# A change to a kernel

A Trainium2 kernel in raw Bass. Each change is traced through the code before it is run; then its result is given, and at the end why.

## The inputs

From the reference program:

~~~python
D_MODEL = 1024
BATCH = 1
SEQ = 256
DEPTH = 2
LRU_WIDTH = D_MODEL // 2
LRU_HEADS = 8
LRU_HEAD_DIM = LRU_WIDTH // LRU_HEADS
CONV_WIDTH = 4
LRU_C = 8.0
RWKV_WIDTH = D_MODEL // 2
RWKV_HEAD_DIM = 64
RWKV_HEADS = RWKV_WIDTH // RWKV_HEAD_DIM
DECAY_LORA = 64
AAA_LORA = 64
GATE_LORA = 128
RWKV_IN = 3 * RWKV_WIDTH + DECAY_LORA + AAA_LORA + GATE_LORA
EVEN_IN = 2 * LRU_WIDTH + RWKV_IN
GN_EPS = 64e-5
DIFF_HEAD_DIM = 64
DIFF_HEADS = D_MODEL // (2 * DIFF_HEAD_DIM)
DIFF_V_DIM = 2 * DIFF_HEAD_DIM
QKV_DIM = 2 * DIFF_HEADS * 2 * DIFF_HEAD_DIM + DIFF_HEADS * DIFF_V_DIM
ROPE_DIM = DIFF_HEAD_DIM // 4
ROPE_THETA = 500000.0
Q_BLOCK = 128
FFN_DIM = 2816
N_EXPERTS = 8
TOP_K = 2
EXPERT_DIM = 3584
RMS_EPS = 1e-6
F32 = jnp.float32
GRID_W = 64
CTX_LEN = 256
QBLK = 128
ROPE_THETA_2 = 10000.0
EPS = 1e-6
POOL_GROUPS = 4
POOL_CH = 64
POOL_DIM = POOL_GROUPS * POOL_CH
POOL_WINDOWS = (2, 4, 8, 16)
HEAD_DIM = 64
GQA_HEADS = 12
GQA_KV_HEADS = 4
MLA_HEADS = 8
MLA_V = 64
def setup_inputs(seed=0):
    out = dict(first_inputs(seed))
    for name, value in second_inputs(seed + 1).items():
        if name != "x":
            out[name + "_2"] = value
    return out
def setup_inputs(seed=0):
    import zlib
    import numpy as np
    out = dict(_drawn_inputs(seed))
    spreads = {}
    factors = {'e_gate_a_b': 8.0,
     'e_gate_x_b': 8.0,
     'e_k_k': 4.963,
     'e_k_a': 2.825,
     'e_gn_w': 3.714,
     'e_gn_b': 3.824,
     'o_k_norm': 3.162,
     'o_lambda_q1': 2.693,
     'o_subln': 3.998,
     'ctx_2': 3.295,
     'l0_ada_b_2': 4.057,
     'l0_norm_mix_2': 5.975,
     'l0_norm_ffn_2': 2.684,
     'l0_pool_scale_2': 5.824,
     'l0_q_gain_2': 8.0,
     'l0_k_gain_2': 8.0,
     'l1_ada_b_2': 4.533,
     'l1_norm_mix_2': 8.0,
     'l1_norm_ffn_2': 2.964,
     'l1_mla_q_a_gain_2': 8.0,
     'l1_mla_kv_a_gain_2': 8.0,
     'l1_mla_w_uq_2': 4.619,
     'l1_mla_q_gain_2': 8.0,
     'l1_mla_k_gain_2': 8.0,
     'l1_na_q_gain_2': 8.0,
     'l1_na_k_gain_2': 8.0,
     'l1_na_rpb_2': 40.765}
    for name, (base, spread) in spreads.items():
        noise = np.random.default_rng([zlib.crc32(name.encode()), seed]).standard_normal(out[name].shape)
        drawn = base * np.exp(spread * noise) if base else spread * noise
        out[name] = jnp.asarray(drawn.astype(out[name].dtype))
    for name, factor in factors.items():
        out[name] = (out[name] * factor).astype(out[name].dtype)
    return out
~~~

## The kernel

This version passes the check below. Parts that the changes do not touch are left out, as marked.

~~~python
import math
import numpy as np
import concourse.bass as bass
from concourse import mybir
from contextlib import ExitStack
P = 128
D = 1024
KD = D // P
T = 256
NT = T // P
F_FFN = 2816
N_EXP = 8
# ... lines 13 to 44 left out
N_STREAM = N_SLOTS_PADDED + N_EXP * NB_EXP
# ... lines 46 to 48 left out
CAP = P
MAX_VISITS = N_EXP + 3
VECS = [("e_ln_mix", 8), ("e_ln_ffn", 8), ("o_ln_mix", 8), ("o_ln_ffn", 8),
# ... lines 52 to 65 left out
CONSTS = [("ident", 128), ("headones", 128), ("ones", 128), ("mask4", 512), ("level", 6 * 128),
          ("scanmask", T), ("causal", 128), ("rope64", 2 * NT * 32), ("rope32", 2 * NT * 16),
          ("iota", 128), ("freq", 8)]
# ... lines 69 to 77 left out
def program(nc, x_in, ctx_in, pos_in, pack_in, const_in, band_in, bias_in, stream_in, out):
# ... lines 79 to 85 left out
    MUL, ADD, SUB, MAX, MIN = ALU.mult, ALU.add, ALU.subtract, ALU.max, ALU.min
    ctx = ExitStack()
    with ctx:
# ... lines 89 to 106 left out
        psum = ctx.enter_context(nc.psum_tensor("psum", [P, 8, 512], f32))
        sems = {}
        def sem(name):
            if name not in sems:
                sems[name] = ctx.enter_context(nc.semaphore(name))
            return sems[name]
# ... lines 113 to 124 left out
        def vec(name, i=0, n=1):
            o = PACK[name][0] + i
            return pack[:, o:o + n]
# ... lines 128 to 130 left out
        def cst(name):
            o, n = CONST[name]
            return const[:, o:o + n]
        ident = cst("ident")
        slot_of = [ring[:, r * SLOT:(r + 1) * SLOT] for r in range(RING)]
        x_tm = x[:, :].rearrange("p (j d) -> p j d", j=NT)
# ... lines 137 to 141 left out
        O_XN, O_HT, O_W = 0, 2048, 6144
        xn = ar(O_XN, 2048, "p (j d) -> p j d", j=NT)
        hT = ar(O_HT, 4096, "p (k t) -> p k t", k=KD)
# ... lines 145 to 165 left out
        roots, rooted = [0], [0]
        eps_col, eps_root = sm("eps_col", 1), sm("eps_root", 1)
        def inverse_root_dve(dve, ssq, width):
            n = ssq.shape[1]
            step(dve, dve.tensor_scalar(mean_sq[:, 0:n], ssq, 1.0 / width, 1e-6, MUL, ADD), "rms_in")
            rooted[0] += 1
            dve.wait_ge(sem("rms_out"), rooted[0])
# ... lines 173 to 175 left out
        def squares_act(act):
            act.activation(eps_root, eps_col, ACT.Sqrt)
            for j in range(NT):
# ... lines 179 to 181 left out
                act.activation(xn[:, j, :], x_tm[:, j, :], ACT.Square, accum_out=ss[:, j:j + 1]).then_inc(sem("x_squares"), 1)
        def tokens_root_act(act, n):
            act.wait_ge(sem("x_squares"), squares[0])
            act.activation(inv_rms[:, 0:n], ss[:, 0:n], ACT.Sqrt, scale=1.0 / D, bias=eps_col).then_inc(sem("rms_out"), 1)
        def tokens_root_dve(dve, n):
            rooted[0] += 1
            dve.wait_ge(sem("rms_out"), rooted[0])
            step(dve, dve.reciprocal(inv_rms[:, 0:n], inv_rms[:, 0:n]), "dve_step")
            return inv_rms[:, 0:n]
        def root_act(act, n):
# ... lines 192 to 198 stand in the diff
            n = NT if rstd_ctx is None else 2 * NT
            rstd = tokens_root_dve(dve, n) if rooted else inverse_root_dve(dve, ss[:, 0:n], D)
            if rstd_ctx is not None:
                step(dve, dve.tensor_copy(rstd_ctx, rstd[:, NT:2 * NT]), "dve_step")
            dve.tensor_scalar(xn[:, 0, :], src[:, 0, :], rstd[:, 0:1], None, MUL)
            step(dve, dve.tensor_scalar(xn[:, 1, :], src[:, 1, :], rstd[:, 1:2], None, MUL), "norm_xn")
            if meanwhile:
                meanwhile()
# ... lines 207 to 218 stand in the diff
        def rows_hi_act(act, k, gain, hi, name):
            for c in range(KD):
                if c % 2 == 0:
                    act.wait_ge(sem("norm_tr"), 4 * k + c // 2 + 1)
                ins = act.activation(hi[:, c, :], chunk_ps(c), ACT.Copy, scale=gain(c))
                if c % 4 == 3:
                    ins.then_inc(sem(name), 1)
        def rows_lo_dve(dve, src, gain, hi, lo, hi_name, hi0, lo_name, filler, rstd_ctx=None):
            rstd = tokens_root_dve(dve, NT if rstd_ctx is None else 2 * NT)
            dve.tensor_scalar(rows_tm[:, 0, :], src[:, 0, :], rstd[:, 0:1], None, MUL)
            step(dve, dve.tensor_scalar(rows_tm[:, 1, :], src[:, 1, :], rstd[:, 1:2], None, MUL), "norm_xn")
            if rstd_ctx is not None:
                step(dve, dve.tensor_copy(rstd_ctx, rstd[:, NT:2 * NT]), "dve_step")
            filler()
            for half in range(2):
                dve.wait_ge(sem(hi_name), hi0 + half + 1)
                for c in range(4 * half, 4 * half + 4):
                    ins = dve.scalar_tensor_tensor(lo[:, c, :], chunk_ps(c), gain(c), hi[:, c, :].bitcast(f32), MUL, SUB)
                if half or lo_name == "px_lo":
                    ins.then_inc(sem(lo_name), 1)
            dve.sem_inc(sem("norm_half"), 1)
            dve.sem_inc(sem("norm_hT"), 1)
        def ctx_squares_dve(dve):
            dve.wait_ge(sem("ctx_in"), 32)
            for j in range(NT):
                step(dve, dve.tensor_tensor_reduce(xn[:, j, :], xc_tm[:, j, :], xc_tm[:, j, :], 1.0, 0.0, MUL, ADD,
                                                   ss[:, NT + j:NT + j + 1]), "dve_step")
        def idle_pe(pe, n, bank=7):
            for _ in range(n):
                pe.matmul(psum[:, bank, :], ident, cst("mask4"), start=True, stop=True)
        def norm_pe(pe, k, xn=xn, bank=0):
            pe.wait_ge(sem("norm_xn"), k + 1)
            for c in range(KD):
                for j in range(NT):
                    ins = pe.transpose(psum[:, bank + c // 2, (c % 2) * T + j * P:(c % 2) * T + j * P + P],
                                       xn[:, j, c * P:(c + 1) * P], ident)
                if c % 2:
                    ins.then_inc(sem("norm_tr"), 1)
# ... lines 257 to 267 left out
        def place(ph, t0, b0, i, it):
            return (ph + i) % RING, it + (t0 + (ph + i) // RING), it * RING + (b0 + i)
# ... lines 270 to 286 left out
        def down_pe(pe, f, at, i, first, last, marks=False):
# ... lines 288 to 291 left out
            for j in range(tiles):
                for hf in range(2):
                    dst = psum[:, f["bank"] - 2 * tiles + 2 * j + hf, :]
                    hi, lo = [d[:, i % 4, hf * 512:(hf + 1) * 512] for d in (d_hi, d_lo)]
                    h_hi, h_lo = f["h_hi"][:, b, j * P:(j + 1) * P], f["h_lo"][:, b, j * P:(j + 1) * P]
                    pe.matmul(dst, h_hi, hi, start=first, stop=False)
# ... lines 298 to 302 left out
        def blocks_pe(pe, f, ph, t0, b0, nb, spread):
            def gu(i, it=0):
                gate_up_pe(pe, f, place(ph, t0, b0, i, it), i)
            def dn(i, it=0):
                down_pe(pe, f, place(ph, t0, b0, i, it), i, i == 0, i == nb - 1, i == nb - 1)
# ... lines 308 to 311 left out
            with pe.Fori(0, loops) as it:
# ... lines 313 to 337 left out
        def blocks_act(act, f, ph, t0, b0, nb):
            def at(i, it=0):
                return place(ph, t0, b0, i, it)
# ... lines 341 to 347 left out
            with act.Fori(0, loops) as it:
# ... lines 349 to 352 left out
        def split_dve(dve, f, at, i, first=0, end=3):
            r, turn, blk = at
            for part in range(first, end):
                o = part * D
                hi, lo = [w[:, i % 2, o:o + D] if part < 2 else d[:, i % 4, :] for w, d in ((w_hi, d_hi), (w_lo, d_lo))]
                dve.wait_ge(sem(f["name"] + "_w_hi"), blk * 3 + (part + 1))
                ins = dve.tensor_tensor(lo, slot_of[r][:, o:o + D], hi.bitcast(f32), SUB)
                if part == 1:
                    ins.then_inc(sem(f["name"] + "_w_lo"), 1)
                elif part == 2:
                    ins.then_inc(f["used"][r], 1)
# ... lines 364 to 373 left out
        def blocks_dve(dve, f, ph, t0, b0, nb, spread):
            def at(i, it=0):
                return place(ph, t0, b0, i, it)
            def stage(i, it=0):
                hidden_dve(dve, f, at(i, it), i)
                if i + 2 < nb:
                    split_dve(dve, f, at(i + 2, it), i + 2)
# ... lines 381 to 397 left out
        def ffn_act(act, k, q, name, gain=None):
# ... lines 399 to 402 left out
            else:
                act.wait_ge(sem("norm_tr"), 4 * k + 4)
# ... lines 405 to 411 left out
        def ffn_x_hi_act(act, f, cond, ready=None):
            for half in range(2):
                ks = slice(4 * half, 4 * half + 4)
                if ready:
                    act.wait_ge(sem(("norm_half", "norm_hT")[half]), ready)
                act.activation(f["x_hi"][:, ks, :], hT[:, ks, T * cond:T * cond + T], ACT.Copy).then_inc(sem("x_hi"), 1)
# ... lines 418 to 468 left out
                step(dve, dve.tensor_tensor(tmp[:, cols], src, scale_row[:, cols], MUL), "dve_step")
                src = tmp[:, cols]
            step(dve, dve.tensor_tensor(dst[:, j, cols], dst[:, j, cols], src, ADD), name)
        def add_tile_dve(dve, dst, j, src, scale_row=None, tmp=None):
            if scale_row is not None:
                step(dve, dve.tensor_tensor(tmp, src, scale_row, MUL), "dve_step")
                src = tmp
            step(dve, dve.tensor_tensor(dst[:, j, :], dst[:, j, :], src, ADD), "dve_step")
# ... lines 477 to 489 left out
        def ada_act(act):
            act.wait_ge(sem("head_in"), 32)
            act.activation(scT, vec("cond", 0, 16), ACT.Silu).then_inc(sem("ada_silu"), 1)
# ... lines 493 to 532 left out
                step(dve, dve.tensor_reduce(dst, parts_ps, AX.X, ADD), "dve_step")
            step(dve, dve.tensor_tensor(mod[l], mod[l], b, ADD), "dve_step")
# ... lines 535 to 539 left out
                    step(dve, dve.scalar_tensor_tensor(geff[:, o:o + 8], sc, 1.0, g, ADD, MUL), "dve_step")
# ... lines 541 to 614 left out
            def S(ins, name="dve_step"):
                step(dve, ins, name)
# ... lines 617 to 652 left out
            def S(ins, name="dve_step"):
                step(dve, ins, name)
# ... lines 655 to 689 left out
        def lru_act(act):
# ... lines 691 to 702 left out
            act.activation(u2, u1, ACT.Sigmoid, scale=2.0 * math.sqrt(2.0 / math.pi)).then_inc(sem("lru_act"), 1)
# ... lines 704 to 715 left out
            def S(ins, name="dve_step"):
                step(dve, ins, name)
# ... lines 718 to 759 left out
        def rwkv_in_act(act):
# ... lines 761 to 781 left out
            act.activation(t4, t4, ACT.Exp, scale=-1.0).then_inc(sem("rw_act"), 1)
# ... lines 783 to 984 left out
            def S(ins, name="dve_step"):
                step(dve, ins, name)
# ... lines 987 to 1014 left out
            def S(ins, name="dve_step"):
                step(dve, ins, name)
# ... lines 1017 to 1075 left out
            def S(ins, name="dve_step"):
                step(dve, ins, name)
# ... lines 1078 to 1161 left out
            step(dve, dve.tensor_tensor(sq, v, v, MUL), "dve_step")
            step(dve, dve.tensor_reduce(ssq, sq, AX.X, ADD), "dve_step")
            rstd = inverse_root_dve(dve, ssq, width)
            step(dve, dve.tensor_tensor(v, v, rstd.unsqueeze(2).to_broadcast([P, groups, width]), MUL), "dve_step")
            if gain is not None:
                step(dve, dve.tensor_tensor(v, v, gain.unsqueeze(1).to_broadcast([P, groups, width]), MUL), "dve_step")
        def rope_dve(dve, x1, x2, cos, sin, tmp, shape):
            a, b = tmp
            step(dve, dve.tensor_tensor(a, x1, sin, MUL), "dve_step")
            step(dve, dve.tensor_tensor(b, x2, sin, MUL), "dve_step")
            step(dve, dve.tensor_tensor(x1, x1, cos, MUL), "dve_step")
            step(dve, dve.tensor_tensor(x2, x2, cos, MUL), "dve_step")
            step(dve, dve.tensor_tensor(x1, x1, b, SUB), "dve_step")
            step(dve, dve.tensor_tensor(x2, x2, a, ADD), "dve_step")
# ... lines 1176 to 1199 left out
            def S(ins, name="dve_step"):
                step(dve, ins, name)
# ... lines 1202 to 1229 left out
        def diff_dve(dve):
            def S(ins, name="dve_step"):
                step(dve, ins, name)
# ... lines 1233 to 1235 left out
            for s in range(N_QKV):
                for i in next_pieces(qkv_split, s):
                    piece_dve(dve, qkv_split, i)
                if s in (2, 3, 5, 6):
# ... lines 1240 to 1247 left out
                    if j:
                        dve.sem_inc(sem("df_rope"), 1)
# ... lines 1250 to 1283 left out
        def diff_act(act):
# ... lines 1285 to 1292 left out
            def exps(n):
# ... lines 1294 to 1297 left out
                for i in range(2):
                    ins = act.activation(dP[:, u, i, 0:w], psum[:, b + i, 0:w], ACT.Exp, bias=d_mx[:, b + i:b + i + 1],
                                         scale=0.125, accum_out=d_rs[:, b + i:b + i + 1])
# ... lines 1301 to 1326 left out
            act.activation(hT[:, 0:4, 0:T], psum[:, 0:2, :].rearrange("p b (c t) -> p (b c) t", c=2), ACT.Copy, scale=subc)\
               .then_inc(sem("mix_fm_act"), 1)
        def diff_pe(pe):
# ... lines 1330 to 1342 left out
            def scores(n):
# ... lines 1344 to 1351 left out
                for i in range(2):
                    ins = pe.matmul(psum[:, b + i, w - P:w], ident, cst("causal"), start=False, stop=True)
# ... lines 1354 to 1388 left out
            out_proj_pe(pe, FIRST["o_out"], hT, range(NT))
        logit = sm("logit", 16)
        top = sm("top", 16)
        topf = sm("topf", 4)
# ... lines 1393 to 1395 left out
        topi = sb("topi", 16, u32)
# ... lines 1397 to 1399 left out
        pick = parts(7168, NT * CAP, "p (j s) -> p j s", j=NT)
# ... lines 1401 to 1405 left out
        gate_s, gate_t = sm("gate_s", 1), sm("gate_t", NT)
        before = ar(8960, P)
        NV = MAX_VISITS + 1
        sel, pos, wgt = [ar(9088 + 16 * i, 16, "p (e j) -> p e j", j=NT) for i in range(3)]
        vsel, vpos, vwgt = [ar(9152 + 2 * NV * i, 2 * NV) for i in range(3)]
        xe_hi, xe_lo = [parts(27648 + D * i, D, "p (k s) -> p k s", k=KD) for i in range(2)]
        AHEAD = 4
        GATHER_AT = 8
        experts = {"name": "moe", "ready": e_ready, "used": e_used, "ahead": AHEAD}
# ... lines 1415 to 1417 left out
        which = ar(10144, 24, "p (n e) -> p n e", e=N_EXP)
        which_tmp = ar(10168, 48, "p (n e) -> p n e", e=N_EXP)
# ... lines 1420 to 1424 left out
        def moe_more(eng):
            eng.wait_ge(sem("moe_plan"), 1)
            return eng.value_load(plan_i[0:1, 12:13], min_val=N_EXP - 1, max_val=MAX_VISITS - 1)
        def moe_count(eng):
            eng.wait_ge(sem("moe_plan"), 1)
            return eng.value_load(plan_i[0:1, 0:1], min_val=N_EXP, max_val=MAX_VISITS)
        def rows_hi(j, ks=slice(0, KD)):
            return row_parts[:, ks, T + j * P:T + (j + 1) * P]
        def moe_pick_rows_pe(pe, dst, k):
            for j in range(NT):
                pe.matmul(dst, rows_hi(j, k), pick[:, j, :], start=(j == 0), stop=False)
                ins = pe.matmul(dst, xn_lo[:, j, k * P:(k + 1) * P], pick[:, j, :], start=False, stop=(j == NT - 1))
            return ins
        def moe_gather_pe(pe, v):
            pe.wait_ge(sem("moe_pick"), v + 1)
            for half in range(2):
                for c in range(4):
                    k = 4 * half + c
                    ins = moe_pick_rows_pe(pe, psum[:, 6 + half, c * CAP:(c + 1) * CAP], k)
                ins.then_inc(sem("moe_gather"), 1)
        def moe_gate_up_pe(pe, at, i, wait_h=True, chunk=None, ctx_part=None):
# ... lines 1446 to 1456 left out
            if i in (2, 3):
                ins = pe.transpose(psum[:, 6 + b, 3 * P:4 * P], pick[:, i - 2, :].bitcast(f32), ident)
                if i == 2:
                    for j in range(NT):
                        ins = pe.matmul(psum[:, 6 + b, 2 * P:2 * P + 1], pick[:, j, :].bitcast(f32), gate_t[:, j:j + 1],
# ... lines 1462 to 1464 left out
            elif ctx_part is not None:
                c, j = ctx_part
                ins = pe.transpose(psum[:, 6 + b, 3 * P:4 * P], xn[:, j, c * P:(c + 1) * P], ident)
# ... lines 1468 to 1472 left out
        def moe_down_pe(pe, at, i):
# ... lines 1474 to 1479 left out
                hi, lo = [d[:, i % 4, hf * 512:(hf + 1) * 512] for d in (d_hi, d_lo)]
                pe.matmul(dst, eh_hi[:, b, :], hi, start=(i == 0), stop=False)
                pe.matmul(dst, eh_hi[:, b, :], lo, start=False, stop=False)
                ins = pe.matmul(dst, eh_lo[:, b, :], hi, start=False, stop=(i == NB_EXP - 1))
# ... lines 1484 to 1490 stand in the diff
                                    mat("router")[:, 8 * k:8 * k + 8], start=(k == 0), stop=(k == KD - 1))
            ins.then_inc(sem("moe_routed"), 1)
            def first_sum(j):
                for hf in range(2):
                    pe.matmul(psum[:, 2 * j + hf, :], ident, x_tm[:, j, hf * 512:(hf + 1) * 512],
                              start=True, stop=False)
            first_sum(0)
            pe.wait_ge(sem("moe_sel"), 1)
            pe.matmul(psum[:, 7, 0:8], before, sel[:, :, 0], start=True, stop=True)
            pe.matmul(psum[:, 7, 8:16], cst("ones"), sel[:, :, 0], start=True, stop=False)
            pe.matmul(psum[:, 7, 8:16], before, sel[:, :, 1], start=False, stop=True)
# ... lines 1502 to 1511 stand in the diff
            pe.wait_ge(sem("moe_gate"), 1)
            def visit(v, more):
                def at(i, it=0):
                    return place(0, v * G_EXP, v * NB_EXP, i, it)
                def step_pe(i, it=0, chunk=None, ctx_part=None):
                    if chunk == 0:
                        pe.wait_ge(sem("moe_pick"), v + 2)
                    if ctx_part == (0, 0):
                        pe.wait_ge(sem("ctx_xn"), 1)
                    moe_gate_up_pe(pe, at(i + 1, it), i + 1, True, chunk, ctx_part)
                    moe_transpose_pe(pe, at(i, it), i)
                    moe_down_pe(pe, at(i - 1, it), i - 1)
                flat = 15 if more else 19
                for i in range(1, flat):
                    step_pe(i, 0, chunk_at(i + 1) if more else None, None if more else ctx_part_at(i + 1))
                with pe.Fori(0, (NB_EXP - 1 - flat) // RING) as it:
                    for u in range(RING):
                        step_pe(flat + u, it)
                last = NB_EXP - 1
                moe_transpose_pe(pe, at(last), last)
                moe_down_pe(pe, at(last - 1), last - 1)
                moe_down_pe(pe, at(last), last)
                if more:
                    pe.wait_ge(sem("moe_xe"), v + 2)
                    moe_gate_up_pe(pe, at(NB_EXP), NB_EXP)
                pe.wait_ge(sem("moe_out_act"), 2 * v + 2)
                for j in range(NT):
                    for hf in range(2):
                        pe.matmul(psum[:, 2 * j + hf, :], giveT[:, j, :], oute_hi[:, hf, :], start=False, stop=False)
                pe.wait_ge(sem("moe_out_dve"), v + 1)
                for j in range(NT):
                    for hf in range(2):
                        ins = pe.matmul(psum[:, 2 * j + hf, :], giveT[:, j, :], oute_lo[hf], start=False,
                                        stop=not more)
                    if not more:
                        ins.then_inc(sem("moe_sum"), 1)
                if more:
                    moe_transpose_pe(pe, at(NB_EXP), NB_EXP)
                    moe_gate_up_pe(pe, at(NB_EXP + 1), NB_EXP + 1)
            moe_transpose_pe(pe, place(0, 0, 0, 0, 0), 0)
            with pe.Fori(0, n_more) as v:
                visit(v, True)
            visit(n_more, False)
        def moe_xe_act(act, v):
            act.wait_ge(sem("moe_gather"), 2 * v + 2)
            for dst in (xe, xe_hi):
                for c in range(4, 8):
                    ins = act.activation(dst[:, c, :], psum[:, 7, (c - 4) * CAP:(c - 3) * CAP], ACT.Copy,
                                         scale=vec("o_ln_ffn", c))
            ins.then_inc(sem("moe_xe_hi"), 1)
        def moe_silu_act(act, at, i):
            r, turn, blk = at
            act.wait_ge(sem("moe_gu"), blk + 1)
            act.activation(e_silu[:, i % 2, :], psum[:, 6 + i % 2, 0:FBLK], ACT.Silu).then_inc(sem("moe_silu"), 1)
        def moe_hi_act(act, at, i):
            r, turn, blk = at
# ... lines 1568 to 1574 stand in the diff
            split_act(act, experts, place(0, 0, 0, 0, 0), 0)
            act.wait_ge(sem("moe_top"), 1)
            act.activation(gts[:, 0:2], gts[:, 2:4], ACT.Exp).then_inc(sem("moe_exp"), 1)
            act.activation(junk[:, 0:2], cst("freq")[:, 0:2], ACT.Silu)
            n_more = moe_more(act)
            moe_xe_act(act, 0)
            split_act(act, experts, place(0, 0, 0, 1, 0), 1)
            def visit(v, more):
                def at(i, it=0):
                    return place(0, v * G_EXP, v * NB_EXP, i, it)
                def stage(i, it=0, chunk=None, ctx_part=None):
                    if ctx_part is not None:
                        c, j = ctx_part
                        act.wait_ge(sem("moe_gu"), at(i, it)[2] + 1)
                        act.activation(hT[:, c, T + j * P:T + j * P + P], psum[:, 6 + i % 2, 3 * P:4 * P], ACT.Identity,
                                       bias=mod[0][:, c, 1:2], scale=ge(0, 0, 1, c))
                    if chunk is not None:
# ... lines 1592 to 1599 stand in the diff
                flat = 18 if more else 22
                for i in range(flat):
                    stage(i, 0, chunk_at(i) if more else None, None if more else ctx_part_at(i))
                    if i == 20:
                        act.activation(l0_x[1][0], hT[:, :, T:2 * T], ACT.Copy).then_inc(sem("l0_x_hi"), 1)
                with act.Fori(0, (26 - flat) // RING) as it:
                    for u in range(RING):
                        stage(flat + u, it)
                for i in range(26, NB_EXP):
                    stage(i)
                if more:
                    act.activation(xe_hi, xe, ACT.Copy).then_inc(sem("moe_xe_hi"), 1)
                moe_hi_act(act, at(NB_EXP - 1), NB_EXP - 1)
                if more:
                    split_act(act, experts, at(NB_EXP + 1), NB_EXP + 1)
                act.wait_ge(sem("moe_dn"), v * NB_EXP + (NB_EXP + AHEAD))
                for hf in range(2):
                    act.activation(oute_hi[:, hf, :], psum[:, 4 + hf, :], ACT.Copy, scale=gate_s)\
                       .then_inc(sem("moe_out_act"), 1)
            with act.Fori(0, n_more) as v:
                visit(v, True)
# ... lines 1621 to 1642 stand in the diff
        def moe_hidden_dve(dve, at, i):
            r, turn, blk = at
            b = i % 2
            dve.wait_ge(sem("moe_silu"), blk + 1)
            if i in (2, 3):
# ... lines 1648 to 1651 left out
        def moe_lo_dve(dve, at, i):
            r, turn, blk = at
            b = i % 2
            dve.wait_ge(sem("moe_h_hi"), blk + 1)
            dve.tensor_tensor(eh_lo[:, b, :], psum[:, 6 + b, 2 * P:3 * P], eh_hi[:, b, :].bitcast(f32), SUB)\
               .then_inc(sem("moe_h"), 1)
        def moe_rows_lo_dve(dve, j):
            dve.wait_ge(sem("moe_rows_hi"), j + 1)
            hi = rows_hi(j).bitcast(f32)
            step(dve, dve.tensor_tensor(xn_lo[:, j, :].rearrange("p (k e) -> p k e", k=KD),
                                        xn[:, j, :].rearrange("p (k e) -> p k e", k=KD), hi, SUB), "dve_step")
        def moe_plan_dve(dve):
            def S(ins, name="dve_step"):
# ... lines 1665 to 1680 stand in the diff
                  "moe_sel" if j else "dve_step")
            for j in range(NT):
                S(dve.tensor_tensor(gts[:, 2 + j:3 + j], top[:, 8 * j + 1:8 * j + 2], top[:, 8 * j:8 * j + 1], SUB),
                  "moe_top" if j else "dve_step")
# ... lines 1685 to 1697 stand in the diff
            iota8 = cst("iota")[:, 0:N_EXP]
            dve.wait_ge(sem("moe_exp"), 1)
            S(dve.tensor_scalar(gts[:, 2:4], gts[:, 0:2], 1.0, None, ADD))
            S(dve.reciprocal(gts[:, 2:4], gts[:, 2:4]))
            S(dve.tensor_tensor(gts[:, 0:2], gts[:, 0:2], gts[:, 2:4], MUL))
            for j in range(NT):
                S(dve.tensor_scalar(oneh, iota8, topf[:, 2 * j + 1:2 * j + 2], gts[:, j:j + 1], ALU.is_equal, MUL))
                S(dve.tensor_scalar(wgt[:, :, j], iota8, topf[:, 2 * j:2 * j + 1], gts[:, 2 + j:3 + j],
# ... lines 1706 to 1712 stand in the diff
            iota8 = cst("iota")[:, 0:N_EXP]
            extra = MAX_VISITS - N_EXP
            S(dve.tensor_tensor(rank, rank, over, SUB))
            for n in range(extra):
                S(dve.scalar_tensor_tensor(which[:, n, :], rank, float(n), over, ALU.is_equal, MUL))
            S(dve.tensor_tensor(which_tmp[:, 0:extra, :], which, iota8.unsqueeze(1).to_broadcast([P, extra, N_EXP]), MUL))
# ... lines 1719 to 1725 stand in the diff
            extra = MAX_VISITS - N_EXP
            for dst, src in pairs:
                for j in range(NT):
                    S(dve.tensor_tensor(which_tmp[:, extra * j:extra * (j + 1), :], which,
                                        src[:, :, j].unsqueeze(1).to_broadcast([P, extra, N_EXP]), MUL))
                S(dve.tensor_reduce(dst[:, 2 * N_EXP:2 * MAX_VISITS].rearrange("p (n j) -> p j n", j=NT),
                                    which_tmp.rearrange("p (j n) e -> p j n e", j=NT), AX.X, ADD))
            if dst is vwgt:
                S(dve.tensor_scalar(vpos[:, 2 * N_EXP:2 * MAX_VISITS], vpos[:, 2 * N_EXP:2 * MAX_VISITS], -float(CAP),
# ... lines 1735 to 1752 stand in the diff
                for i in range(18):
                    stage(i)
                    if i == 1 and not more:
# ... lines 1756 to 1764 stand in the diff
                for i in range(26, NB_EXP):
                    stage(i)
                    if i == 26 and not more:
                        l0_lo_dve(dve, 1, slice(0, KD), 1)
                if more:
                    dve.wait_ge(sem("moe_xe_hi"), v + 2)
                    dve.tensor_tensor(xe_lo, xe, xe_hi.bitcast(f32), SUB).then_inc(sem("moe_xe"), 1)
                moe_lo_dve(dve, at(NB_EXP - 1), NB_EXP - 1)
                if more:
                    split_dve(dve, experts, at(NB_EXP + 1), NB_EXP + 1)
                for hf in range(2):
                    dve.wait_ge(sem("moe_out_act"), 2 * v + (hf + 1))
# ... lines 1777 to 1783 stand in the diff
            for j in range(NT):
                dve.wait_ge(sem("moe_sum"), j + 1)
                step(dve, dve.tensor_copy(x_tm[:, j, :], psum[:, 2 * j:2 * j + 2, :].rearrange("p b n -> p (b n)")),
                     "moe_x")
            l0_piece_dve(dve, 1)
# ... lines 1789 to 1794 left out
        def spread_out_dve(dve, q, dst, bank=6):
            dve.wait_ge(sem("spread_ps"), q + 1)
            step(dve, dve.tensor_copy(dst, psum[:, bank:bank + 2, :].rearrange("p b n -> p (b n)")), "spread_ev")
        def spread_dve(dve, q, layer, idx, cond, dst, diag, bank=6):
            spread_diag_dve(dve, layer, idx, cond, diag)
            spread_out_dve(dve, q, dst, bank)
        def spread_pe(pe, q, diag, bank=6):
            pe.wait_ge(sem("spread_diag"), q + 1)
            for b in range(2):
                ins = pe.matmul(psum[:, bank + b, :], cst("ones"), diag[:, 512 * b:512 * b + 512], start=True, stop=True)
# ... lines 1805 to 1852 left out
        def attn_act(act, units, probs, pT, scale):
            u0 = at_n["act"]
            at_n["act"] += len(units)
            def exps(n):
# ... lines 1857 to 1860 left out
                for i in range(2):
                    ins = act.activation(probs[:, b, i, 0:keys], psum[:, 2 * b + i, 0:keys], ACT.Exp,
                                         bias=at_mx[:, 2 * b + i:2 * b + i + 1], scale=scale,
# ... lines 1864 to 1885 left out
        def attn_dve(dve, units, probs, scale):
            u0 = at_n["dve"]
            at_n["dve"] += len(units)
            def S(ins, name="dve_step"):
                step(dve, ins, name)
            def maxima(n):
# ... lines 1892 to 1894 left out
                S(dve.tensor_scalar(at_mx[:, b:b + 2], at_mx[:, b:b + 2], -scale, None, MUL), "at_max")
# ... lines 1896 to 2057 left out
        def l0_act(act):
# ... lines 2059 to 2069 left out
            for half, ready in ((slice(0, 4), "norm_half"), (slice(4, 8), "norm_hT")):
                act.wait_ge(sem(ready), 5)
                act.activation(l0_x[0][0][:, half, :], hT[:, half, 0:T], ACT.Copy).then_inc(sem("l0_x_hi"), 1)
# ... lines 2073 to 2095 left out
        def l0_heads_dve(dve, q):
            def S(ins, name="dve_step"):
                step(dve, ins, name)
# ... lines 2099 to 2113 left out
            dve.sem_inc(sem("l0_heads"), 1)
        def l0_dve(dve):
            def S(ins, name="dve_step"):
                step(dve, ins, name)
# ... lines 2118 to 2159 left out
            dve.sem_inc(sem("x_sum"), 1)
# ... lines 2161 to 2223 left out
        def pair_act(act):
            split_act(act, swiglu, pair_at(0), 0)
            root_act(act, NT)
            act.wait_ge(sem("norm_tr"), 24)
# ... lines 2228 to 2230 left out
            for i in range(N_PAIR):
# ... lines 2232 to 2237 left out
                if turn:
                    n, c = turn
                    act.wait_ge(sem("pair_tr"), KD * n + c + 1)
                    dst, gain, shift = ((ctx_fm[:, c, :], ge(1, 0, 1, c), mod[1][:, c, 1:2]) if n else
# ... lines 2242 to 2264 left out
        def pair_dve(dve):
            for i in range(N_PAIR):
                half = i // NB_FFN
                hidden_dve(dve, swiglu, pair_at(i), i)
                if i == NB_FFN:
# ... lines 2270 to 2272 left out
                    dve.sem_inc(sem("pair_sum"), 1)
# ... lines 2274 to 2384 left out
        def l1_kv_pe(pe, t):
# ... lines 2386 to 2393 left out
            if t == 3:
                pe.sem_inc(w_used[n % RING], 1)
# ... lines 2396 to 2402 left out
        def l1_q_pe(pe, j, bank):
# ... lines 2404 to 2410 left out
            if j:
                pe.sem_inc(w_used[n % RING], 1)
# ... lines 2413 to 2499 left out
        def l1_act(act):
# ... lines 2501 to 2511 left out
            for half, ready in ((slice(0, 4), "norm_half"), (slice(4, 8), "norm_hT")):
                act.wait_ge(sem(ready), 7)
                act.activation(l1_x[0][0][:, half, :], hT[:, half, 0:T], ACT.Copy).then_inc(sem("px_hi"), 1)
# ... lines 2515 to 2550 left out
            act.activation(mqT[0:96], psum[0:96, 0:4, :].rearrange("p b (h t) -> p (b h) t", h=2), ACT.Copy,
                           scale=96.0 ** -0.5).then_inc(sem("l1_act"), 1)
# ... lines 2553 to 2562 left out
            def S(ins, name="dve_step"):
                step(dve, ins, name)
# ... lines 2565 to 2571 left out
        def l1_dve(dve):
            def S(ins, name="dve_step"):
                step(dve, ins, name)
# ... lines 2575 to 2589 left out
            for j in range(NT):
                add_tile_dve(dve, x_tm, j, psum[:, 2 * j:2 * j + 2, :].rearrange("p b n -> p (b n)"), fB, ftmp)
                dve.sem_inc(sem("x_sum"), 1)
# ... lines 2593 to 2605 left out
            dve.sem_inc(sem("l1_dve"), 1)
# ... lines 2607 to 2614 left out
            dve.sem_inc(sem("l1_dve"), 1)
# ... lines 2616 to 2620 left out
            for c in range(3):
                S(dve.tensor_scalar(cqT[:, c, :], psum[:, 2 + c // 2, (c % 2) * T:(c % 2) * T + T],
                                    vec("l1_mla_q_a_gain_2", c), None, MUL), "l1_dve" if c == 2 else "dve_step")
# ... lines 2624 to 2629 left out
            dve.sem_inc(sem("l1_dve"), 1)
# ... lines 2631 to 2636 left out
            dve.sem_inc(sem("l1_dve"), 1)
            dve.wait_ge(sem("l1_ev"), 8)
            l1_rows_dve(dve, columns(0, C_NK, 8, 64), scratch(8, 64), 64, "l1_na_k_gain_2")
            dve.sem_inc(sem("l1_dve"), 1)
# ... lines 2641 to 2645 left out
        def _(sp):
# ... lines 2647 to 2658 left out
            with sp.Fori(1, min(G_MOE, g_end)) as g:
# ... lines 2660 to 2665 left out
            with sp.Fori(1, (N_EXP - 1) * G_EXP) as g:
# ... lines 2667 to 2671 left out
            with sp.Fori(N_EXP - 1, n_visits) as v:
                expert = sp.value_load(plan_i[0:1, bass.ds(v + 1, 1)], min_val=0, max_val=N_EXP - 1)
                with sp.Fori(0, G_EXP) as g:
# ... lines 2675 to 2683 left out
            with sp.Fori(G_MOE + 1, g0) as g:
# ... lines 2685 to 2690 left out
            with sp.Fori(g0 + 2, g_end) as g:
# ... lines 2692 to 2699 left out
        def _(pe):
# ... lines 2701 to 2714 left out
            idle_pe(pe, 6)
            ffn_pe(pe, 0, "e_ffn")
            idle_pe(pe, 4)
            norm_pe(pe, 2, rows_tm)
            idle_pe(pe, 4)
            diff_pe(pe)
            idle_pe(pe, 3, 5)
# ... lines 2722 to 2726 left out
            idle_pe(pe, 4, 5)
            norm_pe(pe, 7)
            idle_pe(pe, 7)
            gated_ffn_pe(pe, 5, 3, "l1_ffn")
        @block.scalar
        def _(act):
# ... lines 2733 to 2735 left out
            act.activation(lexp, lz, ACT.Exp, scale=-1.0).then_inc(sem("lru_act"), 1)
# ... lines 2737 to 2748 left out
            ffn_act(act, 1, 0, "e_ffn", lambda c: vec("e_ln_ffn", c))
# ... lines 2750 to 2762 left out
        def _(dve):
            dve.wait_ge(sem("x_in"), 16)
            norm_dve(dve, 0, x_tm, lambda c: vec("e_ln_mix", c), None, 0, lambda: dve.wait_ge(sem("head_in"), 32))
# ... lines 2766 to 2777 left out
                first_split_dve(dve, "e_ffn", 0)
            rows_lo_dve(dve, x_tm, lambda c: vec("e_ln_ffn", c), x_hi, x_lo, "x_hi", 0, "x_lo", ahead, ctx_rstd)
            ffn_dve(dve, 0, "e_ffn", None, lambda: ada_mods_dve(dve, 0))
            add_tokens(dve, 0, x_tm)
            rows_lo_dve(dve, x_tm, lambda c: vec("o_ln_mix", c), x_hi, x_lo, "px_hi", 0, "px_lo",
# ... lines 2783 to 2789 stand in the diff
            l0_dve(dve)
            pair_dve(dve)
            l1_dve(dve)
            gated_ffn_dve(dve, 5, 7, 3, 1, 0, x_tm, "l1_ffn")
def constants():
# ... lines 2795 to 2801 left out
    put("ones", np.ones((P, P)))
# ... lines 2803 to 2813 left out
    put("iota", np.broadcast_to(np.arange(P)[None], (P, P)))
# ... lines 2815 to 2818 left out
        src = np.arange(T)[:, None]
# ... lines 2820 to 2824 left out
def packed(i):
# ... lines 2826 to 2839 left out
    mats = {**gate, "w2a2": np.concatenate([i["e_w2"][0], i["e_a2"][0]], 0), "g2": i["e_g2"][0],
            "router": i["o_router"][0].reshape(KD, P, N_EXP).transpose(1, 0, 2), "pool_w": pool}
# ... lines 2842 to 2848 left out
def stream(i):
    w = np.zeros((N_STREAM, P, SLOT), np.float32)
    def columns(n0, m, widths, nk):
        at = 0
# ... lines 2853 to 2880 left out
    for e in range(N_EXP):
# ... lines 2882 to 2925 left out
~~~

## The check

Each version is built for the chip and then run in the instruction-level simulator with its race detector on. The run must end, and the outputs must be finite and agree with the reference within bounds. A version can fail by a data race, a semaphore race, a deadlock, NaN or inf, wrong values, a read of memory that it has not written, or a refusal by the build. The simulator fills memory that was never written with NaN and refuses most reads of bytes that still belong to an earlier tile.

## Change 1, to the kernel above

~~~diff
--- before.py
+++ after.py
@@ -192,7 +192,7 @@
             roots[0] += 1
             act.wait_ge(sem("rms_in"), roots[0])
             act.activation(inv_rms[:, 0:n], mean_sq[:, 0:n], ACT.Sqrt).then_inc(sem("rms_out"), 1)
-        def norm_dve(dve, k, src, gain, shift, off, meanwhile=None, summed=False, xn=xn, rstd_ctx=None, bank=0, rooted=False):
+        def norm_dve(dve, k, src, gain, shift, off, meanwhile=None, summed=False, xn=xn, rstd_ctx=None, bank=0, rooted=False, shared=False):
             for j in range(0 if summed or rooted else NT):
                 step(dve, dve.tensor_tensor_reduce(xn[:, j, :], src[:, j, :], src[:, j, :], 1.0, 0.0, MUL, ADD,
                                                    ss[:, j:j + 1]), "dve_step")
@@ -207,12 +207,16 @@
             for c in range(KD):
                 if c % 2 == 0:
                     dve.wait_ge(sem("norm_tr"), 4 * k + c // 2 + 1)
+                if shared and c % 4 > 1:
+                    continue
                 src_ps = psum[:, bank + c // 2, (c % 2) * T:(c % 2) * T + T]
                 ins = dve.tensor_scalar(hT[:, c, off:off + T], src_ps, gain(c), shift(c) if shift else None, MUL,
                                         *([ADD] if shift else []))
                 if c == KD // 2 - 1:
                     ins.then_inc(sem("norm_half"), 1)
             step(dve, ins, "norm_hT")
+            if shared:
+                dve.sem_inc(sem("norm_half"), 1)
         rows_tm = ar(O_HT, 2048, "p (j d) -> p j d", j=NT)
         def chunk_ps(c):
             return psum[:, c // 2, (c % 2) * T:(c % 2) * T + T]
@@ -1484,7 +1488,9 @@
             ins.then_inc(sem("moe_dn"), 1)
         def moe_pe(pe):
             pe.sem_inc(sem("moe_dn"), AHEAD)
+            idle_pe(pe, 3, 5)
             pe.wait_ge(sem("norm_hT"), 4)
+            pe.wait_ge(sem("norm_act"), 1)
             for j in range(NT):
                 for k in range(KD):
                     ins = pe.matmul(psum[:, 6, 8 * j:8 * j + 8], hT[:, k, j * P:(j + 1) * P],
@@ -1502,10 +1508,9 @@
             for j in range(NT):
                 ins = pe.matmul(psum[:, 7, 16:24], cst("ones"), sel[:, :, j], start=(j == 0), stop=(j == NT - 1))
             ins.then_inc(sem("moe_routed"), 1)
+            moe_gather_pe(pe, 0)
             first_sum(1)
             n_more = moe_more(pe)
-            moe_gather_pe(pe, 0)
-            idle_pe(pe, 4, 4)
             pe.wait_ge(sem("moe_xe"), 1)
             for i in range(2):
                 moe_gate_up_pe(pe, place(0, 0, 0, i, 0), i, False)
@@ -1568,7 +1573,13 @@
             act.wait_ge(sem("moe_tr"), blk + 1)
             act.activation(eh_hi[:, i % 2, :], psum[:, 6 + i % 2, 2 * P:3 * P], ACT.Copy).then_inc(sem("moe_h_hi"), 1)
         def moe_act(act):
-            act.wait_ge(sem("norm_xn"), 4)
+            for c in range(KD):
+                if c % 4 < 2:
+                    continue
+                if c % 2 == 0:
+                    act.wait_ge(sem("norm_tr"), 4 * 3 + c // 2 + 1)
+                ins = act.activation(hT[:, c, 0:T], chunk_ps(c), ACT.Copy, scale=vec("o_ln_ffn", c))
+            ins.then_inc(sem("norm_act"), 1)
             for j in range(NT):
                 act.activation(rows_hi(j), xn[:, j, :].rearrange("p (k e) -> p k e", k=KD), ACT.Copy)\
                    .then_inc(sem("moe_rows_hi"), 1)
@@ -1592,8 +1603,10 @@
                         act.wait_ge(sem("moe_gu"), at(i, it)[2] + 1)
                         act.activation(xe[:, chunk, :], psum[:, 6 + i % 2, 3 * P:4 * P], ACT.Copy,
                                        scale=vec("o_ln_ffn", chunk))
+                    if i == 1:
+                        moe_hi_act(act, at(0, it), 0)
                     moe_silu_act(act, at(i, it), i)
-                    if i:
+                    if i > 1:
                         moe_hi_act(act, at(i - 1, it), i - 1)
                     if i + 2 < NB_EXP or more and i + 2 == NB_EXP:
                         split_act(act, experts, at(i + 2, it), i + 2)
@@ -1621,22 +1634,19 @@
             visit(n_more, False)
         def visit_col(v, j):
             return bass.ds(v * NT + j, 1) if not isinstance(v, int) else slice(v * NT + j, v * NT + j + 1)
-        def moe_gate_dve(dve, v):
-            for j in range(NT):
-                ins = dve.tensor_scalar(gate_t[:, j:j + 1], cst("ones")[:, 0:1], vwgt[:, visit_col(v, j)], None, MUL)
-            return ins
-        def moe_pick_dve(dve, v):
-            for j in range(NT):
-                at = visit_col(v, j)
-                ins = dve.tensor_scalar(pick[:, j, :], cst("iota"), vpos[:, at], vsel[:, at], ALU.is_equal, MUL)
-            ins.then_inc(sem("moe_pick"), 1)
+        def moe_gate_dve(dve, v, j):
+            return dve.tensor_scalar(gate_t[:, j:j + 1], cst("ones")[:, 0:1], vwgt[:, visit_col(v, j)], None, MUL)
+        def moe_pick_dve(dve, v, j):
+            at = visit_col(v, j)
+            ins = dve.tensor_scalar(pick[:, j, :], cst("iota"), vpos[:, at], vsel[:, at], ALU.is_equal, MUL)
+            if j + 1 == NT:
+                ins.then_inc(sem("moe_pick"), 1)
         def moe_xe_dve(dve, v):
             dve.wait_ge(sem("moe_gather"), 2 * v + 1)
             gain = vec("o_ln_ffn", 0, 4).unsqueeze(2).to_broadcast([P, 4, CAP])
             for dst in (xe, xe_hi):
                 ins = dve.tensor_tensor(dst[:, 0:4, :], psum[:, 6, :].rearrange("p (c s) -> p c s", c=4), gain, MUL)
             ins.then_inc(sem("moe_xe_own"), 1)
-            moe_more_visits_dve(dve)
             dve.wait_ge(sem("moe_xe_own"), v + 1)
             dve.wait_ge(sem("moe_xe_hi"), v + 1)
             dve.tensor_tensor(xe_lo, xe, xe_hi.bitcast(f32), SUB).then_inc(sem("moe_xe"), 1)
@@ -1665,16 +1675,17 @@
                 step(dve, ins, name)
             iota8 = cst("iota")[:, 0:N_EXP]
             S(dve.tensor_scalar(before, cst("causal"), 0.0, None, ALU.is_lt))
-            split_dve(dve, experts, place(0, 0, 0, 0, 0), 0)
-            moe_rows_lo_dve(dve, 0)
             for dst in (vsel, vpos, vwgt):
                 S(dve.memset(dst[:, 2 * N_EXP:2 * NV], 0.0))
+            split_dve(dve, experts, place(0, 0, 0, 0, 0), 0, 0, 2)
+            moe_rows_lo_dve(dve, 0)
             dve.wait_ge(sem("moe_routed"), 1)
             S(dve.tensor_copy(logit, psum[:, 6, 0:16]))
             for j in range(NT):
                 S(dve.max(top[:, 8 * j:8 * j + 8], logit[:, 8 * j:8 * j + 8]))
                 S(dve.max_index(topi[:, 8 * j:8 * j + 8], top[:, 8 * j:8 * j + 8], logit[:, 8 * j:8 * j + 8]))
-                S(dve.tensor_copy(topf[:, 2 * j:2 * j + 2], topi[:, 8 * j:8 * j + 2]))
+            S(dve.tensor_copy(topf.rearrange("p (j e) -> p j e", j=NT),
+                              topi[:, :].rearrange("p (j e) -> p j e", j=NT)[:, :, 0:2]))
             for j in range(NT):
                 S(dve.tensor_scalar(oneh, iota8, topf[:, 2 * j:2 * j + 1], None, ALU.is_equal))
                 S(dve.scalar_tensor_tensor(sel[:, :, j], iota8, topf[:, 2 * j + 1:2 * j + 2], oneh, ALU.is_equal, MAX),
@@ -1685,13 +1696,16 @@
             S(dve.tensor_copy(vsel[:, 0:2 * N_EXP], sel.rearrange("p e j -> p (e j)")))
             moe_rows_lo_dve(dve, 1)
             dve.wait_ge(sem("moe_routed"), 2)
+            S(dve.tensor_copy(pos.rearrange("p e j -> p j e"), psum[:, 7, 0:16].rearrange("p (j e) -> p j e", j=NT)))
+            S(dve.tensor_copy(vpos[:, 0:2 * N_EXP], pos.rearrange("p e j -> p (e j)")))
             S(dve.tensor_scalar(over, psum[:, 7, 16:24], float(CAP), None, ALU.is_gt))
+            for j in range(NT):
+                moe_pick_dve(dve, 0, j)
             S(dve.tensor_tensor_scan(rank, cst("ones")[:, 0:N_EXP], over, 0.0, MUL, ADD))
             for n, base in ((0, N_EXP), (12, N_EXP - 1)):
                 S(dve.tensor_scalar(plan_f[:, n:n + 1], rank[:, 7:8], float(base), None, ADD))
                 S(dve.tensor_copy(plan_i[:, n:n + 1], plan_f[:, n:n + 1]), "moe_plan" if n else "dve_step")
-            S(dve.tensor_copy(pos.rearrange("p e j -> p j e"), psum[:, 7, 0:16].rearrange("p (j e) -> p j e", j=NT)))
-            S(dve.tensor_copy(vpos[:, 0:2 * N_EXP], pos.rearrange("p e j -> p (e j)")))
+            split_dve(dve, experts, place(0, 0, 0, 0, 0), 0, 2, 3)
         def moe_weights_dve(dve):
             def S(ins, name="dve_step"):
                 step(dve, ins, name)
@@ -1706,7 +1720,8 @@
                                     ALU.is_equal, MUL))
                 S(dve.tensor_tensor(wgt[:, :, j], wgt[:, :, j], oneh, ADD))
             S(dve.tensor_copy(vwgt[:, 0:2 * N_EXP], wgt.rearrange("p e j -> p (e j)")))
-            moe_gate_dve(dve, 0).then_inc(sem("moe_gate"), 1)
+            moe_gate_dve(dve, 0, 0)
+            moe_gate_dve(dve, 0, 1).then_inc(sem("moe_gate"), 1)
         def moe_more_visits_dve(dve):
             def S(ins, name="dve_step"):
                 step(dve, ins, name)
@@ -1719,7 +1734,6 @@
             S(dve.tensor_reduce(plan_f[:, 9:9 + extra], which_tmp[:, 0:extra, :], AX.X, ADD))
             S(dve.tensor_copy(plan_f[:, 1:9], iota8))
             S(dve.tensor_copy(plan_i[:, 1:12], plan_f[:, 1:12]), "moe_plan")
-            moe_more_values_dve(dve, ((vsel, sel),))
         def moe_more_values_dve(dve, pairs):
             def S(ins, name="dve_step"):
                 step(dve, ins, name)
@@ -1735,18 +1749,17 @@
                                     None, ADD))
         def moe_dve(dve):
             moe_plan_dve(dve)
-            n_more = moe_more(dve)
-            moe_pick_dve(dve, 0)
             moe_weights_dve(dve)
             moe_xe_dve(dve, 0)
             split_dve(dve, experts, place(0, 0, 0, 1, 0), 1)
-            moe_more_values_dve(dve, ((vpos, pos), (vwgt, wgt)))
-            def visit(v, more):
+            def visit(v, more, first=False):
                 def at(i, it=0):
                     return place(0, v * G_EXP, v * NB_EXP, i, it)
                 def stage(i, it=0):
+                    if i == 1:
+                        moe_lo_dve(dve, at(0, it), 0)
                     moe_hidden_dve(dve, at(i, it), i)
-                    if i:
+                    if i > 1:
                         moe_lo_dve(dve, at(i - 1, it), i - 1)
                     if i + 2 < NB_EXP or more and i + 2 == NB_EXP:
                         split_dve(dve, experts, at(i + 2, it), i + 2)
@@ -1756,9 +1769,14 @@
                         for j in range(NT):
                             ins = dve.tensor_scalar(xn[:, j, :], xc_tm[:, j, :], ctx_rstd[:, j:j + 1], None, MUL)
                         ins.then_inc(sem("ctx_xn"), 1)
-                    if i == 3 and more:
-                        moe_gate_dve(dve, v + 1)
-                        moe_pick_dve(dve, v + 1)
+                    if more and i in (3, 4):
+                        moe_pick_dve(dve, v + 1, i - 3)
+                    if more and i in (5, 6):
+                        moe_gate_dve(dve, v + 1, i - 5)
+                    if first and i == 6:
+                        moe_more_visits_dve(dve)
+                    if first and i == 8:
+                        moe_more_values_dve(dve, ((vsel, sel), (vpos, pos), (vwgt, wgt)))
                 with dve.Fori(0, 2) as it:
                     for u in range(RING):
                         stage(18 + u, it)
@@ -1777,7 +1795,9 @@
                     ins = dve.scalar_tensor_tensor(oute_lo[hf], psum[:, 4 + hf, :].rearrange("p (k t) -> p k t", k=2), gate_s,
                                                    oute_hi[:, hf, :].bitcast(f32).rearrange("p (k t) -> p k t", k=2), MUL, SUB)
                 ins.then_inc(sem("moe_out_dve"), 1)
-            with dve.Fori(0, n_more) as v:
+            visit(0, True, True)
+            n_more = moe_more(dve)
+            with dve.Fori(1, n_more) as v:
                 visit(v, True)
             visit(n_more, False)
             l0_piece_dve(dve, 0)
@@ -2783,7 +2803,7 @@
                         lambda: first_pieces_dve(dve, qkv_split, 0, 1))
             dve.wait_ge(sem("ctx_in"), 32)
             diff_dve(dve)
-            norm_dve(dve, 3, x_tm, lambda c: vec("o_ln_ffn", c), None, 0, None, rooted=True)
+            norm_dve(dve, 3, x_tm, lambda c: vec("o_ln_ffn", c), None, 0, None, rooted=True, shared=True)
             moe_dve(dve)
             norm_dve(dve, 4, x_tm, lambda c: ge(0, 0, 0, c), lambda c: mod[0][:, c, 0:1], 0,
                      lambda: [l0_piece_dve(dve, i) for i in (2, 3)], True, l0_xn)
~~~

### Trace

1. Hunks in the diff's order.
   - `norm_dve` gains `shared`, which skips c = 2, 3, 6, 7 and moves the `norm_half` increment to the end.
   - `moe_pe` adds `idle_pe(pe, 3, 5)` (bank 5) and a wait on the new semaphore `norm_act`. The gather (banks 6, 7) moves ahead of `first_sum(1)` and `moe_more`, and the bank 4 idling goes.
   - `moe_act` evacuates the four skipped chunks and drops its `norm_xn` wait.
   - ACT stage 1 does `moe_hi_act` for block 0 before the silu of block 1.
   - `moe_gate_dve` and `moe_pick_dve` take `j`. `moe_xe_dve` drops the extra-visit planning.
   - `moe_plan_dve`: memset moved, block 0 split cut into parts 0–1 and 2, one `topf` copy, picks and positions placed before the plan.
   - DVE visits: lo(0) before hidden(1), picks at i = 3, 4, gates at 5, 6, planning at 6 and 8 of an unrolled visit 0, then `Fori(1, n_more)`.
   - The k = 3 call passes `shared=True`.

2. Shared evacuation: do the two engines meet in a bank? `c // 2` puts DVE's c = 0, 1 in bank 0 and 4, 5 in bank 2. ACT's 2, 3 are in bank 1 and 6, 7 in bank 3. ACT waits `norm_tr` ≥ 12+1+1 = 14 for bank 1 and 16 for bank 3. Three earlier norms at four increments each make 12, so 14 and 16 mean those banks are transposed. PE is then writing a later bank or none. All four banks stay disjoint between the engines.

3. Does the skipped c = 3 lose a `norm_half`? `if c == KD // 2 - 1` is passed over by `continue`, and `dve.sem_inc(sem("norm_half"), 1)` after the step restores it. The later `act.wait_ge(sem(ready), 5)` still counts one per norm. `ins` at the end is c = 5, a real instruction, so `norm_hT` reaches 4.

4. Who orders the router's read of hT, and `first_sum` over banks 0–3? PE waits `norm_hT` ≥ 4 and `norm_act` ≥ 1. The latter sits on c = 7, ACT's last of four; the Trainium skill's tensor-engine page calls ACT strict FIFO. Both sets of reads are over before bank 0 is restarted. ACT's write of hT[:, 2:4, 0:T] over the earlier `mix_fm_act` data needs out_proj to have read it. PE issues those matmuls before the k = 3 transposes, and that page has matmuls complete in program order, so `norm_tr` 14 covers them.

5. The removed `act.wait_ge(sem("norm_xn"), 4)`: is xn still known to be complete before `rows_hi`? `norm_pe` does `pe.wait_ge(sem("norm_xn"), k + 1)` before its transposes, and ACT waits for `norm_tr` 16 before its c = 6. The order carries through PE. `rows_hi` writes columns T and up, apart from 0:T.

6. `idle_pe(pe, 3, 5)` before the waits writes bank 5. The kernel already idles on bank 5 straight after `diff_pe`, and `norm_xn` 4 comes after the residual additions. The evacuations in progress are in banks 0–3, so nothing is reading bank 5.

7. The early gather: could it overwrite bank 7 counts before DVE reads them? `moe_gather_pe` waits `moe_pick` ≥ 1. On DVE the order is pos copy (7, 0:16), vpos, `over` (7, 16:24), each through `S`, then the picks. `S` serves as a completion wait in this file's chains. Bank 6 logits were copied earlier. The gather's operands `rows_hi` and `xn_lo` are complete because both `moe_rows_lo_dve` calls precede the picks, and those waited `moe_rows_hi` 1 and 2. vsel is copied just above.

8. Can the start cycle? PE: gather, first_sum(1), `moe_more` (plan 1), wait `moe_xe` 1. DVE: picks, rank, plan, split part 2, weights, xe. ACT: rows, split 0, `moe_top`, exp, `moe_more`, xe. DVE part 2 waits for ACT's split 0, which ACT issues before any wait on the plan. Weights wait `moe_exp`, which follows `moe_top`, incremented in the plan. Each wait looks backward, and PE's `moe_gate` wait comes after that.

9. Split in two calls: parts 0 and 1 increment `moe_w_lo` at part 1, and part 2 increments `used[r]`. Counts are unchanged, and the slot is released only after its third part is read. PE's down for block 0 uses d_lo much later; the wait inside `moe_down_pe` is left out, though its semaphore totals do not move.

10. `topf` copy: `topf` [P,4] becomes [P,2,2]; `topi` [P,16] becomes [P,2,8] cut to 0:2, again [P,2,2]. Elements land at 2j+e, as before. uint32 to fp32 on DVE is the same conversion.

11. Stage 1 exchange. ACT: silu(0), split 2, hi(0) waiting for transpose(0), silu(1). DVE: hidden(0), lo(0) waiting for hi(0), hidden(1) waiting for silu(1). PE in visit 0: gate_up 0, 1, transpose 0, and only then gate_up 2. In later visits PE does transpose(28) before gate_up(29). Transpose(0) needs hidden(0), which needs only silu(0). The loop does not close on itself. While DVE reads bank 6 for lo(0), ACT may read bank 7 for silu(1): different banks.

12. Picks split over stages: PE reads pick[:, 0] and pick[:, 1] at gate_up 2 and pick[:, 1] at gate_up 3. DVE rewrites column 0 after hidden(3) and column 1 after hidden(4), each behind a silu that waited `moe_gu` for its block. PE's `chunk == 0` waits `moe_pick` ≥ v+2; `GATHER_AT = 8` puts that well past stage 4, though `chunk_at` is left out.

13. Gates now follow the `moe_pick` increment, so does PE see gate_t? It reads it at gate_up 2 of visit v+1. Between, PE does `pe.wait_ge(sem("moe_xe"), v + 2)`, incremented by DVE at the end of visit v, past stage 6. The overwrite at stage 5 comes after hidden(5), so the old read at gate_up 2 is finished.

14. Late planning: visit 0 picks visit 1 (columns 2, 3 of vsel, vpos, vwgt), all filled before. Columns 16 and up are filled at stage 8 of visit 0 and first read when v+1 = 8. `vwgt` is last in the pairs, so the vpos shift by CAP still runs after vpos is reduced. `S` uses static counts and stands only in the unrolled visit, under `first`. The trips are 0, then 1..n_more−1, then n_more: the same set, with n_more at least 7.

15. SP: `plan_i[0:1, v+1]` is read for v ≥ 7, after a loop over the first seven experts, so a `moe_plan` 2 raised at block 6 comes early enough if its wait follows that loop. Those lines are left out. The plan_i columns 1:12 written at stage 6 are apart from 0 and 12, read by other engines. Whether `which` and `which_tmp` at 10144–10215 overlap a buffer used in early stages is likewise not printed; the removed call to `moe_more_values_dve` already ran beside ACT's and PE's visit work.

16. No fault found. The riskiest access is the gather's write of bank 7 moved ahead of the plan; it closes on `pe.wait_ge(sem("moe_pick"), v + 1)` together with the `over` step placed before the picks. The remaining doubt is SP's unseen wait and the arena's unseen addresses. The forecast is a pass.

Verdict before the run: it passes the check (chance of passing: 82 in 100).

### Result

The version passed the check. It also gave the right result on a Trainium2 chip.

## Why change 1 passed

A near version failed with a data race:

~~~text
PsumBankConflict: PSUM bank conflict (core 0): PE WRITE(psum) and the earlier DVE READ(psum) both use PSUM bank 7, partitions 0-31, and nothing orders them: the earlier instruction is DVE instruction #654 and engine PE is only synchronized with DVE instructions through #653.
Prior Instruction I-14799 : DVE TensorScalarPtr out=[dt.float32@small_set+528:[[768, 128], [1, 8]]] in=[dt.float32@psum_set+3600:[[4096, 128], [1, 8]], 128] op0=AluOpType.is_gt reverse0=False op1=AluOpType.bypass reverse1=False apply_transpose=False is_tensor_scalar_addr=False is_scalar_tensor_tensor=False is_tensor_tensor_scan=False negate_second_output=False  update:S[dve_step]++1
[cut]
~~~

From that version to this one:

~~~diff
--- before.py
+++ after.py
@@ -1695,16 +1695,16 @@
                   "moe_top" if j else "dve_step")
             S(dve.tensor_copy(vsel[:, 0:2 * N_EXP], sel.rearrange("p e j -> p (e j)")))
-            split_dve(dve, experts, place(0, 0, 0, 0, 0), 0, 2, 3)
+            moe_rows_lo_dve(dve, 1)
             dve.wait_ge(sem("moe_routed"), 2)
             S(dve.tensor_copy(pos.rearrange("p e j -> p j e"), psum[:, 7, 0:16].rearrange("p (j e) -> p j e", j=NT)))
             S(dve.tensor_copy(vpos[:, 0:2 * N_EXP], pos.rearrange("p e j -> p (e j)")))
-            moe_rows_lo_dve(dve, 1)
+            S(dve.tensor_scalar(over, psum[:, 7, 16:24], float(CAP), None, ALU.is_gt))
             for j in range(NT):
                 moe_pick_dve(dve, 0, j)
-            S(dve.tensor_scalar(over, psum[:, 7, 16:24], float(CAP), None, ALU.is_gt))
             S(dve.tensor_tensor_scan(rank, cst("ones")[:, 0:N_EXP], over, 0.0, MUL, ADD))
             for n, base in ((0, N_EXP), (12, N_EXP - 1)):
                 S(dve.tensor_scalar(plan_f[:, n:n + 1], rank[:, 7:8], float(base), None, ADD))
                 S(dve.tensor_copy(plan_i[:, n:n + 1], plan_f[:, n:n + 1]), "moe_plan" if n else "dve_step")
+            split_dve(dve, experts, place(0, 0, 0, 0, 0), 0, 2, 3)
         def moe_weights_dve(dve):
             def S(ins, name="dve_step"):
~~~

The easiest place to break is `moe_gather_pe(pe, 0)`, now ahead of `n_more = moe_more(pe)`. It writes banks 6 and 7, and bank 7 still holds the counts that DVE reads. Before the change, the gather followed PE's wait on `moe_plan`, which DVE raises after `over` has been used. Now only `pe.wait_ge(sem("moe_pick"), v + 1)` stands in front of it. The order holds because the `pos` copy and `S(dve.tensor_scalar(over, psum[:, 7, 16:24], ...))` both stand before the picks that raise `moe_pick`.

The near version put `over` after the picks. Its message names DVE instruction #654, an `is_gt` against 128 reading 8 floats at `psum_set+3600`: 3600 − 7·512 = 16, so bank 7, columns 16 to 23, which is `over`. PE was synchronized only through #653, likely the second pick. PE's write is likely the gather's, as the message does not print that instruction.

The deciding rule, from the PSUM page, is that TensorE and VectorE may not touch one bank and quadrant at once. Different columns of the bank do not help.

The trace in hindsight. The forecast was right. Step 7 decided it: both bank 7 reads, columns 0:16 and 16:24, precede the picks, and step 16 names this as the riskiest access, which the near version's message confirms. Recounted and correct: `norm_tr` 14 and 16, `topf` as [P,2,2], `n_more` at least 7, columns from 16 first read at v+1 = 8. Steps 6, 9, 12 and 15 rested partly on left-out lines: earlier readers of bank 5, `moe_down_pe`'s wait, `chunk_at`, SP's second `moe_plan` wait and the arena's neighbours. The pass settles these for the simulator, and the chip run gave the right result.

To carry over. When a PSUM write is moved ahead of a wait, list every read and write of that bank by other engines, other columns included, and check that each is ordered before the increment the write still waits for.
